# A change to a kernel

A Trainium2 kernel in raw Bass. Each change is traced through the code before it is run; then its result is given, and at the end why.

## The inputs

From the reference program:

~~~python
D_MODEL = 1024
BATCH = 1
SEQ = 512
DEPTH = 2
HEAD_DIM = 64
HEADS_A = 8
VDIM_A = 2 * HEAD_DIM
WIDTH_A = HEADS_A * VDIM_A
DILATED_GROUPS = ((128, 1), (512, 4), (2048, 16))
N_GROUPS_B = 3
HEADS_PER_GROUP_B = 4
HEADS_B = N_GROUPS_B * HEADS_PER_GROUP_B
WIDTH_B = HEADS_PER_GROUP_B * HEAD_DIM
D_FF = 4 * D_MODEL
ROPE_THETA = 500000.0
ROT_FRACTION = 4
Q_BLOCK = 128
EPS = 1e-6
NEG_INF = -1e30
Q_A_COLS = HEADS_A * 2 * HEAD_DIM
K_A_COLS = HEADS_A * 2 * HEAD_DIM
V_A_COLS = HEADS_A * VDIM_A
QKV_B_COLS = HEADS_B * HEAD_DIM
GATE_COLS = 2 * D_MODEL
IN_COLS = Q_A_COLS + K_A_COLS + V_A_COLS + 3 * QKV_B_COLS + GATE_COLS
IN_SPLITS = (
    Q_A_COLS,
    Q_A_COLS + K_A_COLS,
    Q_A_COLS + K_A_COLS + V_A_COLS,
    Q_A_COLS + K_A_COLS + V_A_COLS + QKV_B_COLS,
    Q_A_COLS + K_A_COLS + V_A_COLS + 2 * QKV_B_COLS,
    Q_A_COLS + K_A_COLS + V_A_COLS + 3 * QKV_B_COLS,
)
DEPTH_2 = 1
GRID_W = 64
CTX_LEN = 256
N_MOD = 6
MLA_HEADS = 4
MLA_NOPE = 128
def setup_inputs(seed=0):
    out = dict(first_inputs(seed))
    for name, value in second_inputs(seed + 1).items():
        if name != "x":
            out[name + "_2"] = value
    return out
def setup_inputs(seed=0):
    import zlib
    import numpy as np
    out = dict(_drawn_inputs(seed))
    spreads = {}
    factors = {'norm_mix_g': 8.0,
     'norm_mlp_g': 2.691,
     'qk_gain_a': 8.0,
     'lambda_a': 8.0,
     'subln_g_a': 8.0,
     'qk_gain_b': 8.0,
     'gate_bias': 8.0,
     'ctx_2': 6.885,
     'c_ctx_2': 3.566,
     'b_ada_2': 8.0,
     'g_norm1_2': 32.764,
     'g_cq_2': 47.748,
     'w_uq_2': 4.277,
     'g_ckv_2': 56.733,
     'g_qn_2': 42.21,
     'g_kn_2': 45.189,
     'conv_qk_2': 21.878,
     'b_igate_2': 64.0,
     'b_fgate_2': 4.682,
     'g_mlstm_2': 64.0,
     'g_norm2_2': 64.0}
    for name, (base, spread) in spreads.items():
        noise = np.random.default_rng([zlib.crc32(name.encode()), seed]).standard_normal(out[name].shape)
        drawn = base * np.exp(spread * noise) if base else spread * noise
        out[name] = __import__('jax').numpy.asarray(drawn.astype(out[name].dtype))
    for name, factor in factors.items():
        out[name] = (out[name] * factor).astype(out[name].dtype)
    return out
~~~

## The kernel

This version passes the check below. Parts that the changes do not touch are left out, as marked.

~~~python
from contextlib import ExitStack, contextmanager
import numpy as np
import concourse.bass as bass
from concourse import mybir
F32 = mybir.dt.float32
F32R = mybir.dt.float32r
I32 = mybir.dt.int32
U32 = mybir.dt.uint32
BF16 = mybir.dt.bfloat16
ACT = mybir.ActivationFunctionType
ALU = mybir.AluOpType
X = mybir.AxisListType.X
# ... lines 13 to 21 left out
HEADS_A = 8
# ... lines 23 to 80 left out
def bank(ps, i, n=BANK):
# ... lines 82 to 92 left out
A_FIRST, B_FIRST = 24, 88
A_STEPS, B_STEPS = HEADS_A * TB, 4 * TB
# ... lines 95 to 183 left out
def mix_stage(nc, M, V, E, d, layer, norm):
    s = V.small
    names = ([f"raw_here{n}" for n in range(RAWS)] +
             ["hi_done", "lo_dve", "lo_pool", "tile_used", "unit_done", "freed_even", "freed_odd", "squared", "summed",
              "rooted", "roped", "qk_turned", "turned", "o_turned", "ob_turned", "turned_back", "scored", "peaked", "exped",
              "weighed", "valued", "o_taken", "o_squared", "o_ms", "o_rooted", "o_normed", "z_ready", "b_taken", "ob_high",
# ... lines 190 to 192 left out
    with stage(nc, *names) as (block, *sems):
        raw_here = sems[:RAWS]
        (hi_done, lo_dve, lo_pool, tile_used, unit_done, freed_even, freed_odd, squared, summed,
         rooted, roped, qk_turned, turned, o_turned, ob_turned, turned_back, scored, peaked, exped,
         weighed, valued, o_taken, o_squared, o_ms, o_rooted, o_normed, z_ready, b_taken, ob_high,
# ... lines 198 to 225 left out
        def _(sp):
# ... lines 227 to 230 left out
            for i in range(TILES):
# ... lines 232 to 238 left out
                elif i < GATE_TILE:
# ... lines 240 to 251 left out
        @block.gpsimd
        def _(pool):
            for i in LATE:
                n = width(i)
                pool.wait_ge(hi_done, i + 1)
                pool.tensor_tensor(V.w[:, LO, i % SLOTS_W, 0:n], V.raw[:, i % RAWS, 0:n], V.w[:, HI, i % SLOTS_W, 0:n],
                                   ALU.subtract).then_inc(lo_pool, 1)
            add_squares(pool, squares, total, sq_made, sq_added)
        @block.tensor
        def _(pe):
            back = 0
            qk_back = {}
            def group(u, k):
                kind, _, _, b = unit_kind(u)
                if k == 0 and u >= 6:
                    pe.wait_ge(freed[u % 2], u // 2 if u >= 10 else u // 2 - 1 if u >= 8 else 1)
                if kind == "G":
                    i = u
                    if k == 0:
                        pe.wait_ge(*lo_count(i))
                    for n, (x, y) in enumerate(PASSES):
                        last = pe.matmul(proj(u), V.w[:, x, i % SLOTS_W, k * P:(k + 1) * P], M.H[:, y, k],
                                         start=k + n == 0, stop=k == KB - 1 and n == 2)
                else:
                    i = u // 4 * 4 + k // 2
                    if b == 0 and k % 2 == 0:
                        pe.wait_ge(*lo_count(i))
                    n_cols = width(i) // 2
                    for n, (x, y) in enumerate(PASSES):
                        last = pe.matmul(proj(u, n_cols), M.H[:, x, k, b * P:(b + 1) * P],
                                         V.w[:, y, i % SLOTS_W, k % 2 * n_cols:(k % 2 + 1) * n_cols],
                                         start=k + n == 0, stop=k == KB - 1 and n == 2)
                    if b == 3 and k % 2 == 1 and k < KB - 1:
                        last.then_inc(tile_used, 1)
                if k == KB - 1:
                    last.then_inc(unit_done, 1)
            def a_scores(n):
                h, b = a_step(n)
                if n >= 2:
                    pe.wait_ge(exped, 2 * (n - 1))
                if n % 16 == 0:
                    pe.wait_ge(turned_back, qk_back[12 * (n // 16) + 7])
                q, k = V.aq[n // 16], V.ak[n // 16]
                for c in range(2):
                    last = pe.matmul(bank(M.ps, 2 + 2 * (n % 2) + c), q[c * 64:(c + 1) * 64, h % 4, b * P:(b + 1) * P],
                                     k[c * 64:(c + 1) * 64, h % 4, :], start=True, stop=True)
                last.then_inc(scored, 1)
            def b_scores(n):
                pair, hh, b = b_step(n)
                rows = slice(hh * 64, hh * 64 + 64)
                o = (2 + 2 * (n % 2)) * BANK
                if n >= 2:
                    pe.wait_ge(peaked, A_STEPS + n - 1)
                else:
                    pe.wait_ge(exped, 2 * A_STEPS)
                if n % 8 == 0:
                    pe.wait_ge(turned_back, qk_back[24 + 12 * pair + 7])
                q, k = V.bq[pair], V.bk[pair]
                pe.matmul(M.ps[:, o:o + T], q[rows, 0, b * P:(b + 1) * P], k[rows, 0, :], start=True, stop=True)
                for g in (1, 2):
                    last = pe.matmul(M.ps[:, o + T + (g - 1) * P:o + T + g * P], q[rows, g, b * P:(b + 1) * P],
                                     k[rows, g, b * P:(b + 1) * P], start=True, stop=True)
                last.then_inc(scored, 1)
            def a_turns(n):
                pe.wait_ge(weighed, n + 1)
                for c in range(TB):
                    last = pe.transpose(M.ps[:, SIX + c * P:SIX + (c + 1) * P], V.wa[:, n % 2, c * P:(c + 1) * P],
                                        M.ident[:, :])
                last.then_inc(turned, 1)
            def b_turns(n):
                pe.wait_ge(exped, 2 * A_STEPS + n + 1)
                pe.wait_ge(o_taken, A_STEPS)
                if n:
                    pe.wait_ge(b_taken, n)
                for c in range(6):
                    last = pe.transpose(M.ps[:, SIX + c * P:SIX + (c + 1) * P], V.pb[:, n % 2, c * P:(c + 1) * P],
                                        M.ident[:, :])
                last.then_inc(turned, 1)
            def a_values(n):
                h, b = a_step(n)
                if n >= 4:
                    pe.wait_ge(o_taken, n - 3)
                if n % 16 == 0:
                    pe.wait_ge(freed_even, (12 * (n // 16) + 12) // 2)
                    pe.wait_ge(freed_odd, (12 * (n // 16) + 12) // 2)
                for c in range(TB):
                    last = pe.matmul(M.ps[:, SEVEN + b * P:SEVEN + (b + 1) * P], V.waT[:, n % 2, c * P:(c + 1) * P],
                                     V.av[n // 16][:, c, h % 4 * P:(h % 4 + 1) * P], start=c == 0, stop=c == TB - 1)
                last.then_inc(valued, 1)
            def b_values(n):
                pair, hh, b = b_step(n)
                if n % 8 == 0:
                    pe.wait_ge(freed_even, (24 + 12 * pair + 12) // 2)
                    pe.wait_ge(freed_odd, (24 + 12 * pair + 12) // 2)
                o = SEVEN + 256 + n % 4 * 64
                for c in range(6):
                    g, kb = (0, c) if c < TB else (c - TB + 1, b)
                    last = pe.matmul(M.ps[:, o:o + 64], V.pbT[:, n % 2, c * P:(c + 1) * P],
                                     V.bv[pair][:, kb, g * P + hh * 64:g * P + hh * 64 + 64], start=c == 0, stop=c == 5)
                last.then_inc(valued, 1)
            pe.matmul(M.ps[:, SIX:SIX + 2], M.ones[:, :], M.lam[:, :], start=True, stop=True).then_inc(lam_summed, 1)
            for j in range(HALVES):
                first = A_FIRST if j < B_FIRST else B_FIRST
                n, odd = divmod(j - first, 2)
                in_a, in_b = A_FIRST <= j < B_FIRST, B_FIRST <= j < B_FIRST + 2 * B_STEPS
                if in_a and not odd:
                    if n == 0:
                        a_scores(0)
                    if n + 1 < A_STEPS:
                        a_scores(n + 1)
                if in_b and not odd:
                    if n == 0:
                        b_scores(0)
                    if n + 1 < B_STEPS:
                        b_scores(n + 1)
                if j < OPENING:
                    pe.wait_ge(h_ready, j + 1)
                    for b in range(TB):
                        group(b, j)
                else:
                    for kg in range(groups_until(j), groups_until(j + 1)):
                        group(kg // KB, kg % KB)
                if (in_a or in_b) and not odd:
                    if back:
                        pe.wait_ge(turned_back, back)
# ... lines 377 to 392 stand in the diff
                        pe.wait_ge(turned_back, back)
                    if in_b and n >= 10:
                        pe.wait_ge(ob_low, 1)
                    pe.wait_ge(roped, qk_count(u) + 1)
                    for c in range(4 if kind == "A" else 3):
                        last = pe.transpose(M.ps[:, SIX + c * P:SIX + (c + 1) * P],
                                            V.qn[:, qk_count(u) % 2, c * P:(c + 1) * P], M.ident[:, :])
                    last.then_inc(qk_turned, 1)
# ... lines 401 to 408 stand in the diff
                            last = pe.transpose(M.ps[:, SIX + c * P:SIX + (c + 1) * P], V.o[:, h % 2, c, :], M.ident[:, :])
                        last.then_inc(o_turned, 1)
                        back += 1
                    if j in (B_FIRST + 19, B_FIRST + 35):
                        pair = (j - B_FIRST - 19) // 16
                        pe.wait_ge(turned_back, back)
                        pe.wait_ge(b_taken, 8 * pair + 8)
                        for c in range(TB):
                            last = pe.transpose(M.ps[:, SIX + c * P:SIX + (c + 1) * P], V.o[:, pair, c, :], M.ident[:, :])
                        last.then_inc(ob_turned, 1)
            pe.wait_ge(ob_low, 2)
            for m in range(KB):
                u = WB_UNIT + m
                pe.wait_ge(freed[u % 2], u // 2)
                i = WB_TILE + m // 4
                if m % 4 == 0:
                    pe.wait_ge(*lo_count(i))
                for k in range(2):
                    at = (m % 4 * 2 + k) * P
                    for n, (x, y) in enumerate(PASSES):
                        last = pe.matmul(proj(u), V.w[:, x, i % SLOTS_W, at:at + P], V.ob[:, y, k],
                                         start=k + n == 0, stop=k == 1 and n == 2)
                last.then_inc(unit_done, 1)
            for m in range(KB):
                u = WA_UNIT + m
                pe.wait_ge(freed[u % 2], u // 2)
                i = WA_TILE + m
                pe.wait_ge(*lo_count(i))
                for k in range(KB):
                    if m == 0:
                        pe.wait_ge(oa_low, k + 1)
                    for n, (x, y) in enumerate(PASSES):
                        last = pe.matmul(proj(u), V.w[:, x, i % SLOTS_W, k * P:(k + 1) * P], M.H[:, y, k],
                                         start=k + n == 0, stop=k == KB - 1 and n == 2)
                last.then_inc(unit_done, 1)
            for m in range(KB):
                u = OUT_UNIT + m
                pe.wait_ge(freed[u % 2], u // 2)
                i = OUT_TILE + m
                pe.wait_ge(*lo_count(i))
                for k in range(KB):
                    if m == 0:
                        pe.wait_ge(y_ready, k + 1)
                    for n, (x, y) in enumerate(PASSES):
                        last = pe.matmul(proj(u), V.w[:, x, i % SLOTS_W, k * P:(k + 1) * P], V.y[y][:, k],
                                         start=k + n == 0, stop=k == KB - 1 and n == 2)
                last.then_inc(unit_done, 1)
            sum_squares(pe, M, bank(M.ps, 6), squares, total, sq_made, sq_added)
        @block.scalar
        def _(act):
            step = Steps(act, act_done)
            act.preload_act_table_set(LN_EXP)
            entry_root(act, step, M, V.norm, sums, root)
            def high_next(j):
                act.wait_ge(next_here[j], 16)
                act.copy(E.v[:, HI, j], E.tiles[:, j]).then_inc(next_high, 1)
            def square(m):
                u = OUT_UNIT + m
                act.wait_ge(freed[u % 2], u // 2 + 1)
                if m >= 3:
                    act.wait_ge(sq_added, m - 3 if m > 3 else 1)
                act.activation(squares[m % 3], M.x[:, m], ACT.Square).then_inc(sq_made, 1)
            def high(i):
                n = width(i)
                act.wait_ge(raw_here[i % RAWS], 16 * (i // RAWS + 1))
                was = i - SLOTS_W
                if was >= 0:
                    if was >= GATE_TILE:
                        act.wait_ge(unit_done, was + 1 if was < WB_TILE else (WB_UNIT + 4 * (was - WB_TILE) + 4
                                                                              if was < WA_TILE else was + 7))
                    elif was % 4 == 3:
                        act.wait_ge(unit_done, was + 1)
                    else:
                        act.wait_ge(tile_used, was // 4 * 3 + was % 4 + 1)
                act.copy(V.w[:, HI, i % SLOTS_W, 0:n], V.raw[:, i % RAWS, 0:n]).then_inc(hi_done, 1)
            def unit_first(u):
                kind, part, which, b = unit_kind(u)
                act.wait_ge(unit_done, u + 1)
                if kind == "G":
                    if u == GATE_UNIT:
                        act.wait_ge(valued, A_STEPS + 8)
                    if u == GATE_UNIT + 12:
                        act.wait_ge(valued, A_STEPS + 16)
# ... lines 492 to 516 left out
                kind, part, which, b = unit_kind(u)
                act.wait_ge(qk_turned, qk_count(u) + 1)
                if kind == "B" and b == 0:
                    act.wait_ge(valued, 16 * part + 16)
                if kind == "A":
                    dst, n, gain = (V.aq, V.ak)[which][part], 4, M.gcol[:, which:which + 1]
                else:
                    dst, n, gain = (V.bq, V.bk)[which][part], 3, M.gcol[:, 2 + which:3 + which]
                act.activation(dst[:, :, b * P:(b + 1) * P],
                               M.ps[:, SIX:SIX + n * P].rearrange("p (c t) -> p c t", c=n), ACT.Identity,
                               scale=gain).then_inc(turned_back, 1)
            def a_exp(n):
                h, b = a_step(n)
                act.wait_ge(peaked, n + 1)
                if n >= 2:
                    act.wait_ge(weighed, n - 1)
                for c in range(2):
                    at = h % 2 * 8 + b * 2 + c
                    act.activation(V.pa[:, n % 2, c], bank(M.ps, 2 + 2 * (n % 2) + c), ACT.Exp,
                                   bias=s["peak_a"][:, n % 2 * 2 + c:n % 2 * 2 + c + 1],
                                   accum_out=s["za"][:, at:at + 1]).then_inc(exped, 1)
            def b_exp(n):
                act.wait_ge(peaked, A_STEPS + n + 1)
                if n >= 2:
                    act.wait_ge(turned, A_STEPS + n - 1)
                    act.wait_ge(z_ready, n - 1)
                else:
                    act.wait_ge(weighed, A_STEPS)
                    act.wait_ge(turned, A_STEPS)
                act.activation(V.pb[:, n % 2], V.sb[:, n % 2], ACT.Exp, bias=s["peak_b"][:, n % 2:n % 2 + 1], scale=-1.0,
                               accum_out=s["zb"][:, n % 2:n % 2 + 1]).then_inc(exped, 1)
            def a_back(n):
                act.wait_ge(turned, n + 1)
                if n >= 2:
                    act.wait_ge(valued, n - 1)
                act.copy(V.waT[:, n % 2], bank(M.ps, 6)).then_inc(turned_back, 1)
            def b_back(n):
                act.wait_ge(turned, A_STEPS + n + 1)
                act.wait_ge(valued, A_STEPS + n - 1 if n >= 2 else A_STEPS)
                act.copy(V.pbT[:, n % 2], M.ps[:, SIX:SIX + W_B]).then_inc(turned_back, 1)
            def a_post(n):
                h, b = a_step(n)
                act.wait_ge(o_taken, n + 1)
                step(act.activation(s["sq_o"][:, :], V.o[:, h % 2, b, :], ACT.Square,
                                    accum_out=s["ssq_o"][:, h % 2 * 4 + b:h % 2 * 4 + b + 1]))
                if b == TB - 1:
                    act.sem_inc(o_squared, 1)
            def head_root(h):
                act.wait_ge(o_ms, h + 1)
                if h:
                    act.wait_ge(o_rooted, h)
                    act.wait_ge(o_normed, h)
                step(act.activation(s["ln_o"][:, :], s["ms"][:, 0:4], ACT.Ln, bias=M.eps[:, 0:1], scale=1.0 / 128))
                act.activation(s["rs_o"][:, :], s["ln_o"][:, :], ACT.Exp, scale=-0.5).then_inc(o_rooted, 1)
            def b_post(n):
                pair, hh, b = b_step(n)
                act.wait_ge(valued, A_STEPS + n + 1)
                act.wait_ge(z_ready, n + 1)
                if n % 8 == 0:
                    act.wait_ge(o_turned, HEADS_A - 1 + pair)
                o = SEVEN + 256 + n % 4 * 64
                act.activation(V.o[:, pair, b, hh * 64:hh * 64 + 64], M.ps[:, o:o + 64], ACT.Identity,
                               scale=s["rzb"][:, n % 2:n % 2 + 1]).then_inc(b_taken, 1)
            high(0)
            high(1)
            for k in range(KB):
                entry_high(act, M, V.norm, shift_col, k, h_scaled, h_high)
                if k in (1, 3, 5):
                    high(2 + k // 2)
            act.wait_ge(lam_summed, 1)
            act.activation(M.lam[:, :], M.ps[:, SIX:SIX + 2], ACT.Exp).then_inc(lam_exped, 1)
            for j in range(HALVES + 1):
                first = A_FIRST if j <= B_FIRST else B_FIRST
                n, odd = divmod(j - first, 2)
                in_a, in_b = A_FIRST <= j < B_FIRST, B_FIRST <= j < B_FIRST + 2 * B_STEPS
                if j >= 20:
# ... lines 593 to 600 stand in the diff
                    if j in (B_FIRST + 20, B_FIRST + 36):
                        pair = (j - B_FIRST - 20) // 16
                        act.wait_ge(ob_turned, pair + 1)
                        act.copy(V.ob[:, HI, pair], bank(M.ps, 6)).then_inc(ob_high, 1)
                for u in chained(j):
                    unit_first(u)
                if j < 20:
                    for u in back_before(j):
                        unit_back(u)
                if not odd:
                    if in_a:
                        if n == 0:
                            a_exp(0)
                        if n + 1 < A_STEPS:
                            a_exp(n + 1)
                    if in_b:
                        m = (j - B_FIRST) // 2
                        if m == 0:
# ... lines 619 to 626 stand in the diff
                    unit_root(u)
                for i in due(j):
                    high(i)
                if not odd:
                    if in_a:
# ... lines 632 to 639 stand in the diff
                act.sem_inc(opened, 1)
            act.wait_ge(unit_done, WB_UNIT)
            for k in range(KB):
                act.copy(M.H[:, HI, k], V.oa[:, k]).then_inc(oa_high, 1)
            high(WB_TILE + SLOTS_W)
            for m in range(KB, 2 * KB):
                act.wait_ge(freed[m % 2], (GATE_UNIT + m) // 2 + 1)
                step(act.activation(V.gate[m], V.gate[m], ACT.Sigmoid))
                act.sem_inc(opened, 1)
            high(WB_TILE + 1 + SLOTS_W)
            for m in range(KB):
                high(WA_TILE + SLOTS_W + m)
                act.wait_ge(mixed, m + 1)
                act.copy(V.y[HI][:, m], V.qn[:, m % 2]).then_inc(y_high, 1)
            for i in range(WA_TILE + SLOTS_W + KB, TILES):
                high(i)
                square(i - WA_TILE - SLOTS_W - KB)
            for m in range(TILES - WA_TILE - SLOTS_W - KB, KB):
                if m < 7:
                    high_next(m - 3)
                square(m)
        @block.vector
        def _(dve):
            step = Steps(dve, dve_done)
            def low(i):
                if i in LATE:
                    return
                n = width(i)
                dve.wait_ge(hi_done, i + 1)
                dve.tensor_tensor(V.w[:, LO, i % SLOTS_W, 0:n], V.raw[:, i % RAWS, 0:n], V.w[:, HI, i % SLOTS_W, 0:n],
                                  ALU.subtract).then_inc(lo_dve, 1)
            def unit_sum(u):
                if not is_qk(u):
                    return
                heads = 8 if unit_kind(u)[0] == "A" else 6
                ssq, _ = slot(u)
                dve.wait_ge(squared, qk_count(u) + 1)
                dve.tensor_reduce(ssq[:, 0:heads], V.sq[:, 0:heads * 64].rearrange("p (h d) -> p h d", d=64), X,
                                  ALU.add).then_inc(summed, 1)
            def unit_rope(u):
                if not is_qk(u):
                    return
                kind, part, which, b = unit_kind(u)
                heads = 8 if kind == "A" else 6
                table = which if kind == "A" else 2 + which
                at = qk_count(u)
                ssq, rs = slot(u)
                ssq, rs = ssq[:, 0:heads], rs[:, 0:heads]
                dve.wait_ge(rooted, at + 1)
                refine(step, dve, rs, ssq, 1.0 / 64, s["work"][:, 0:heads])
                if at >= 2:
                    dve.wait_ge(qk_turned, at - 1)
                q = V.qn[:, at % 2, 0:heads * 64].rearrange("p (h d) -> p h d", d=64)
                dve.tensor_tensor(q, proj(u, heads * 64).rearrange("p (h d) -> p h d", d=64),
                                  rs.unsqueeze(2).broadcast_to([P, heads, 64]), ALU.mult).then_inc(freed[u % 2], 1)
                dve.wait_ge(freed[u % 2], u // 2 + 1)
                if at:
                    dve.wait_ge(roped, at)
                cc = M.CC[:, table, b].unsqueeze(1).broadcast_to([P, heads, 16])
                ss = M.SS[:, table, b]
                t1 = s["t1"][:, 0:heads * 16].rearrange("p (h d) -> p h d", d=16)
                t2 = s["t2"][:, 0:heads * 16].rearrange("p (h d) -> p h d", d=16)
                step(dve.tensor_tensor(t1, q[:, :, 0:16], cc, ALU.mult))
                for x in range(2):
                    step(dve.tensor_tensor(t2[:, :, x * 8:x * 8 + 8], q[:, :, 8 - x * 8:16 - x * 8],
                                           ss[:, x * 8:x * 8 + 8].unsqueeze(1).broadcast_to([P, heads, 8]), ALU.mult))
                dve.tensor_tensor(q[:, :, 0:16], t1, t2, ALU.add).then_inc(roped, 1)
            def a_peak(n):
                dve.wait_ge(scored, n + 1)
                if n >= 2:
                    dve.wait_ge(exped, 2 * (n - 1))
                src = M.ps[:, (2 + 2 * (n % 2)) * BANK:(4 + 2 * (n % 2)) * BANK]
                dve.tensor_reduce(s["peak_a"][:, n % 2 * 2:n % 2 * 2 + 2], src.rearrange("p (c k) -> p c k", c=2), X,
                                  ALU.max, negate=True).then_inc(peaked, 1)
            def b_peak(n):
                dve.wait_ge(scored, A_STEPS + n + 1)
                if n >= 2:
                    dve.wait_ge(exped, 2 * A_STEPS + n - 1)
                elif n == 0:
                    dve.wait_ge(mask_here, 16)
                    dve.wait_ge(weighed, A_STEPS)
                o = (2 + 2 * (n % 2)) * BANK
                dve.tensor_tensor_reduce(V.sb[:, n % 2], M.ps[:, o:o + W_B], V.mask[:, n % TB], 1.0, 3.0e38, ALU.add, ALU.min,
                                         accum_out=s["peak_b"][:, n % 2:n % 2 + 1]).then_inc(peaked, 1)
            def a_weigh(n):
                h, b = a_step(n)
                at = h % 2 * 8 + b * 2
                dve.wait_ge(exped, 2 * n + 2)
                if n:
                    dve.wait_ge(weighed, n)
                step(dve.reciprocal(s["r"][:, 0:1], s["za"][:, at + 1:at + 2]))
                step(dve.tensor_scalar(s["r"][:, 1:2], s["za"][:, at:at + 1], M.nlam[:, 0:1], s["r"][:, 0:1],
                                       ALU.mult, ALU.mult))
                if n >= 2:
                    dve.wait_ge(turned, n - 1)
                dve.scalar_tensor_tensor(V.wa[:, n % 2], V.pa[:, n % 2, 1], s["r"][:, 1:2], V.pa[:, n % 2, 0],
                                         ALU.mult, ALU.add).then_inc(weighed, 1)
            def b_inverse(n):
                dve.wait_ge(exped, 2 * A_STEPS + n + 1)
                if n >= 2:
                    dve.wait_ge(b_taken, n - 1)
                dve.reciprocal(s["rzb"][:, n % 2:n % 2 + 1], s["zb"][:, n % 2:n % 2 + 1]).then_inc(z_ready, 1)
            def a_take(n):
                h, b = a_step(n)
                dve.wait_ge(valued, n + 1)
                if n >= 8 and b == 0:
                    dve.wait_ge(o_turned, h - 1)
                dve.tensor_copy(V.o[:, h % 2, b, :], M.ps[:, SEVEN + b * P:SEVEN + (b + 1) * P]).then_inc(o_taken, 1)
            def head_mean(h):
                z0 = s["za"][:, h % 2 * 8:h % 2 * 8 + 8].rearrange("p (b c) -> p b c", c=2)[:, :, 0]
                dve.wait_ge(o_squared, h + 1)
                step(dve.reciprocal(s["rz0"][:, :], z0))
                step(dve.tensor_tensor(s["ms"][:, 0:4], s["ssq_o"][:, h % 2 * 4:h % 2 * 4 + 4], s["rz0"][:, :], ALU.mult))
                dve.tensor_tensor(s["ms"][:, 0:4], s["ms"][:, 0:4], s["rz0"][:, :], ALU.mult).then_inc(o_ms, 1)
            def head_norm(h):
                dve.wait_ge(o_rooted, h + 1)
                refine(step, dve, s["rs_o"][:, :], s["ms"][:, 0:4], 1.0 / 128, s["work_o"][:, :])
                step(dve.tensor_tensor(s["rs_o"][:, :], s["rs_o"][:, :], s["rz0"][:, :], ALU.mult))
                dve.tensor_tensor(V.o[:, h % 2], V.o[:, h % 2], s["rs_o"][:, :].unsqueeze(2).broadcast_to([P, TB, P]),
                                  ALU.mult).then_inc(o_normed, 1)
            def late_sum(n):
                if n == 0:
                    dve.wait_ge(M.late_here[1], 16)
                dve.wait_ge(M.late_here[0], 16 * (n + 1))
                dve.tensor_tensor_reduce(V.late[:, :], V.late[:, :], V.late_row[:, :], 1.0, 0.0, ALU.mult,
                                         ALU.add, accum_out=M.mod[:, SOON + n, 0:1]).then_inc(late_used, 1)
                if n == late_sums - 1:
                    dve.wait_ge(late_used, late_sums)
                    at, wide = COLS["ada_b"]
                    step(dve.tensor_tensor(M.mod[:, SOON:wide, 0], M.mod[:, SOON:wide, 0], M.cols[:, at + SOON:at + wide],
                                           ALU.add))
            def low_next(j):
                dve.wait_ge(next_high, j + 1)
                dve.tensor_tensor(E.v[:, LO, j], E.tiles[:, j], E.v[:, HI, j], ALU.subtract).then_inc(next_low, 1)
            step(dve.scalar_tensor_tensor(M.gs[:, :], scale_col, 1.0, g_col, ALU.add, ALU.mult))
            entry_rows(dve, step, M, V.norm, sums, shift_col, root, h_scaled, h_plain, h_high, h_ready)
            dve.wait_ge(lam_exped, 1)
            step(dve.tensor_tensor(M.nlam[:, :], M.lam[:, 1:2], M.lam[:, 0:1], ALU.subtract))
            at, wide = COLS["lam_init"]
            step(dve.tensor_tensor(M.nlam[:, :], M.nlam[:, :], M.cols[:, at:at + 1], ALU.subtract))
            done = 0
            for j in range(HALVES + 1):
                odd = j % 2
# ... lines 783 to 790 stand in the diff
                        if n + 1 < A_STEPS:
                            a_peak(n + 1)
                        if n == 0:
                            a_weigh(0)
                    if in_b:
                        if n == 0:
                            b_peak(0)
                        if n + 1 < B_STEPS:
                            b_peak(n + 1)
                        if n == 0:
                            b_inverse(0)
# ... lines 802 to 807 stand in the diff
                    unit_sum(u)
                for i in due(j):
                    low(i)
                if odd and j < 20 and done < late_sums:
                    late_sum(done)
                    done += 1
                for u in chained(j):
                    unit_rope(u)
                if j in (B_FIRST + 20, B_FIRST + 36):
# ... lines 817 to 826 stand in the diff
            for m in range(KB):
                u = WB_UNIT + m
                dve.wait_ge(unit_done, u + 1)
                dve.wait_ge(opened, m + 1)
                dve.tensor_tensor(V.gate[m], V.gate[m], proj(u), ALU.mult).then_inc(freed[u % 2], 1)
                dve.wait_ge(oa_high, m + 1)
                dve.tensor_tensor(M.H[:, LO, m], V.oa[:, m], M.H[:, HI, m], ALU.subtract).then_inc(oa_low, 1)
            low(WB_TILE + SLOTS_W)
            low(WB_TILE + 1 + SLOTS_W)
            for m in range(KB):
                u = WA_UNIT + m
                low(WA_TILE + SLOTS_W + m)
                dve.wait_ge(unit_done, u + 1)
                dve.wait_ge(opened, KB + m + 1)
                dve.tensor_tensor(V.gate[KB + m], V.gate[KB + m], proj(u), ALU.mult).then_inc(freed[u % 2], 1)
                dve.wait_ge(freed[u % 2], u // 2 + 1)
                if m >= 2:
                    dve.wait_ge(y_ready, m - 1)
                elif m == 0:
                    dve.wait_ge(qk_turned, qk_count(GATE_UNIT))
                dve.tensor_tensor(V.qn[:, m % 2], V.gate[KB + m], V.gate[m], ALU.add).then_inc(mixed, 1)
                dve.wait_ge(y_high, m + 1)
                dve.tensor_tensor(V.y[LO][:, m], V.qn[:, m % 2], V.y[HI][:, m], ALU.subtract).then_inc(y_ready, 1)
            for m in range(KB):
                u = OUT_UNIT + m
                dve.wait_ge(unit_done, u + 1)
                dve.scalar_tensor_tensor(M.x[:, m], proj(u), M.mod[:, 2 * KB + m, 0:1], M.x[:, m], ALU.mult,
                                         ALU.add).then_inc(freed[u % 2], 1)
                if WA_TILE + SLOTS_W + KB + m < TILES:
                    low(WA_TILE + SLOTS_W + KB + m)
                elif m < 7:
                    low_next(m - 3)
def add_squares(pool, squares, total, sq_made, sq_added, tiles=range(1, KB - 1)):
    for m in tiles:
        pool.wait_ge(sq_made, m + 1)
        if m > 1:
            pool.wait_ge(sq_added, m - 1)
        pool.tensor_tensor(total, squares[0] if m == 1 else total, squares[m % 3], ALU.add).then_inc(sq_added, 1)
def sum_squares(pe, M, out, squares, total, sq_made, sq_added):
    pe.wait_ge(sq_added, KB - 2)
    pe.matmul(out, M.ones[:, :], total, start=True, stop=False)
    pe.wait_ge(sq_made, KB)
    pe.matmul(out, M.ones[:, :], squares[(KB - 1) % 3], start=False, stop=True)
def entry_places(nc, name, base, offset):
    def at(part, start, *shape):
        return nc.alloc_sbuf_tensor_at(f"{name}_{part}", [P, *shape], F32, offset=base + 1024 * (offset + start))
    N = Named()
    N.ln, N.rstd, N.work = at("ln", 0, T), at("rstd", 2, T), at("work", 4, T)
    N.tmp, N.raw = at("tmp", 6, 2, T), at("raw", 10, 2, T)
    return N
def entry_root(act, step, M, N, sums, root):
    step(act.activation(N.ln[:, :], sums, ACT.Ln, bias=M.eps[:, 0:1], scale=1.0 / D))
    act.activation(N.rstd[:, :], N.ln[:, :], ACT.Exp, scale=-0.5).then_inc(root, 1)
def entry_high(act, M, N, shift_col, k, scaled, h_high):
    act.wait_ge(scaled, k + 1)
    act.activation(M.H[:, HI, k], N.tmp[:, k % 2], ACT.Identity, bias=shift_col[:, k:k + 1],
                   scale=M.gs[:, k:k + 1]).then_inc(h_high, 1)
def entry_rows(dve, step, M, N, sums, shift_col, root, scaled, plain, h_high, h_ready):
    def scale(k):
        if k >= 2:
            dve.wait_ge(h_high, k - 1)
            dve.wait_ge(plain, k - 1)
        dve.tensor_tensor(N.tmp[:, k % 2], M.x[:, k], N.rstd[:, :], ALU.mult).then_inc(scaled, 1)
    dve.wait_ge(root, 1)
    refine(step, dve, N.rstd[:, :], sums, 1.0 / D, N.work[:, :])
    scale(0)
    for k in range(KB):
        dve.wait_ge(scaled, k + 1)
        if k >= 2:
            dve.wait_ge(h_ready, k - 1)
        dve.tensor_scalar(N.raw[:, k % 2], N.tmp[:, k % 2], M.gs[:, k:k + 1], shift_col[:, k:k + 1], ALU.mult,
                          ALU.add).then_inc(plain, 1)
        if k + 1 < KB:
            scale(k + 1)
        dve.wait_ge(plain, k + 1)
        dve.wait_ge(h_high, k + 1)
        dve.tensor_tensor(M.H[:, LO, k], N.raw[:, k % 2], M.H[:, HI, k], ALU.subtract).then_inc(h_ready, 1)
# ... lines 904 to 918 left out
def gated_mlp_stage(nc, M, E, u_tiles, v_tiles, first, groups, side, norm, sums_bank, next_cols=None, ctx=None):
# ... lines 920 to 923 left out
    with stage(nc, *[f"u_here{j}" for j in range(G)],
# ... lines 925 to 1051 left out
        def _(act):
# ... lines 1053 to 1082 left out
            def activations(g, more):
                for j in range(G):
# ... lines 1085 to 1091 left out
                    elif more:
# ... lines 1093 to 1116 left out
        def _(dve):
# ... lines 1118 to 1137 left out
            def scales(g, more, beside=None):
                for j in range(G):
# ... lines 1140 to 1146 left out
                    elif more:
# ... lines 1148 to 1753 left out
def attend_stage(nc, M, N, d):
# ... lines 1755 to 1784 left out
    with stage(nc, "raw_here0", "raw_here1", "raw_here2", "v_done", "v_copied", "q_done", "k_done", "q_sq", "k_sq",
# ... lines 1786 to 1825 left out
        def _(pe):
# ... lines 1827 to 1869 left out
            def chunk(c, i):
# ... lines 1871 to 1873 left out
                elif i == 1:
# ... lines 1875 to 2098 left out
        def _(dve):
# ... lines 2100 to 2159 left out
            def chunk(c, i):
                if i == 0:
                    open_combo(c)
                elif i < 7:
# ... lines 2164 to 2886 left out
def build(nc, d, out):
    with ExitStack() as ctx:
# ... lines 2889 to 2891 left out
        M.ps = ctx.enter_context(nc.psum_tensor("ps", [P, 8 * BANK], F32))
        M.side_here = [[ctx.enter_context(nc.semaphore(f"side_here{layer}_{j}")) for j in range(5)]
                       for layer in range(2)]
        M.kept = [ctx.enter_context(nc.semaphore(f"kept_{n}")) for n in ("even", "odd")]
# ... lines 2896 to 3059 left out
~~~

## The check

Each version is built for the chip and then run in the instruction-level simulator with its race detector on. The run must end, and the outputs must be finite and agree with the reference within bounds. A version can fail by a data race, a semaphore race, a deadlock, NaN or inf, wrong values, a read of memory that it has not written, or a refusal by the build. The simulator fills memory that was never written with NaN and refuses most reads of bytes that still belong to an earlier tile. The race detector takes semaphore waits and drains, with what follows from them, as order. Queue order serves between TensorE's matmuls and transposes, except in the row-tile case below; on another engine it does not order a compute instruction's write after an earlier compute instruction's read, whatever the distance. It also counts as data races, when nothing orders them, two engines on one PSUM bank and 32-partition quadrant, reads included; two matmuls from different row tiles of one tiling mode into one bank and quadrant; and two Pool instructions in which different Q7 cores both read or both write the same 16 partitions, the cores being counted from each operand's start partition. A wait on an engine's compute instruction covers its earlier compute instructions. Most reads of SBUF or PSUM bytes last written under another tensor's name are refused, padding included.

## Change 1, to the kernel above

~~~diff
--- before.py
+++ after.py
@@ -377,16 +377,17 @@
                     if in_b and 10 <= n:
                         pe.wait_ge(ob_low, 1)
                     if in_a:
+                        if n:
+                            a_values(n - 1)
                         a_turns(n)
                     else:
+                        if n == 0:
+                            a_values(A_STEPS - 1)
                         b_turns(n)
                     back += 1
-                if (in_a or in_b) and odd:
+                if in_b and odd:
                     pe.wait_ge(turned_back, back)
-                    if in_a:
-                        a_values(n)
-                    else:
-                        b_values(n)
+                    b_values(n)
                 for u in turned_after(j):
                     kind = unit_kind(u)[0]
                     if back:
@@ -401,8 +402,8 @@
                     back += 1
                     qk_back[u] = back
                 if j % 2 == 1:
-                    if j >= A_FIRST + 11 and (j - A_FIRST - 11) % 8 == 0 and (j - A_FIRST - 11) // 8 < HEADS_A:
-                        h = (j - A_FIRST - 11) // 8
+                    if j >= A_FIRST + 13 and (j - A_FIRST - 13) % 8 == 0 and (j - A_FIRST - 13) // 8 < HEADS_A:
+                        h = (j - A_FIRST - 13) // 8
                         pe.wait_ge(turned_back, back)
                         pe.wait_ge(o_normed, h + 1)
                         for c in range(TB):
@@ -593,8 +594,8 @@
                     for u in back_before(j):
                         unit_back(u)
                 if not odd:
-                    if j >= A_FIRST + 12 and (j - A_FIRST - 12) % 8 == 0 and (j - A_FIRST - 12) // 8 < HEADS_A:
-                        h = (j - A_FIRST - 12) // 8
+                    if j >= A_FIRST + 14 and (j - A_FIRST - 14) % 8 == 0 and (j - A_FIRST - 14) // 8 < HEADS_A:
+                        h = (j - A_FIRST - 14) // 8
                         act.wait_ge(o_turned, h + 1)
                         act.activation(V.oa[:, h], bank(M.ps, 6), ACT.Identity,
                                        scale=M.subln[:, 0:1]).then_inc(turned_back, 1)
@@ -619,8 +620,8 @@
                             b_exp(0)
                         if m + 1 < B_STEPS:
                             b_exp(m + 1)
-                    if A_FIRST < j <= B_FIRST:
-                        a_post((j - A_FIRST) // 2 - 1)
+                    if j > A_FIRST + 9 and (j - A_FIRST - 10) % 8 == 0 and (j - A_FIRST - 10) // 8 < HEADS_A:
+                        head_root((j - A_FIRST - 10) // 8)
                     if B_FIRST < j <= B_FIRST + 2 * B_STEPS:
                         b_post((j - B_FIRST) // 2 - 1)
                 for u in chained(j):
@@ -632,8 +633,8 @@
                         a_back(n)
                     if in_b:
                         b_back((j - B_FIRST) // 2)
-                elif j > A_FIRST + 8 and (j - A_FIRST - 9) % 8 == 0 and (j - A_FIRST - 9) // 8 < HEADS_A:
-                    head_root((j - A_FIRST - 9) // 8)
+                elif A_FIRST + 2 < j <= B_FIRST + 1:
+                    a_post((j - A_FIRST - 1) // 2 - 1)
             for m in range(KB):
                 act.wait_ge(freed[m % 2], (GATE_UNIT + m) // 2 + 1)
                 step(act.activation(V.gate[m], V.gate[m], ACT.Sigmoid))
@@ -783,8 +784,6 @@
                 in_a, in_b = A_FIRST <= j < B_FIRST, B_FIRST <= j < B_FIRST + 2 * B_STEPS
                 n = (j - (A_FIRST if in_a else B_FIRST)) // 2
                 if not odd:
-                    if A_FIRST < j <= B_FIRST:
-                        a_take((j - A_FIRST) // 2 - 1)
                     if in_a:
                         if n == 0:
                             a_peak(0)
@@ -802,6 +801,8 @@
                 else:
                     if in_a and n + 1 < A_STEPS:
                         a_weigh(n + 1)
+                    if A_FIRST + 2 < j <= B_FIRST + 1:
+                        a_take((j - A_FIRST - 1) // 2 - 1)
                     if in_b and n + 1 < B_STEPS:
                         b_inverse(n + 1)
                 for u in chained(j):
@@ -817,10 +818,10 @@
                     pair = (j - B_FIRST - 20) // 16
                     dve.wait_ge(ob_high, pair + 1)
                     dve.tensor_tensor(V.ob[:, LO, pair], bank(M.ps, 6), V.ob[:, HI, pair], ALU.subtract).then_inc(ob_low, 1)
-                if not odd and j > A_FIRST and (j - A_FIRST - 8) % 8 == 0 and 0 <= (j - A_FIRST - 8) // 8 < HEADS_A:
-                    head_mean((j - A_FIRST - 8) // 8)
                 if odd and j > A_FIRST + 8 and (j - A_FIRST - 9) % 8 == 0 and (j - A_FIRST - 9) // 8 < HEADS_A:
-                    head_norm((j - A_FIRST - 9) // 8)
+                    head_mean((j - A_FIRST - 9) // 8)
+                if not odd and j > A_FIRST + 9 and (j - A_FIRST - 10) % 8 == 0 and (j - A_FIRST - 10) // 8 < HEADS_A:
+                    head_norm((j - A_FIRST - 10) // 8)
                 if odd and j >= 20 and done < late_sums:
                     late_sum(done)
                     done += 1
~~~

### Trace

**Step 1, the hunks.**
- PE 377: in the A phase `a_values(n - 1)` now precedes `a_turns(n)` at even j. `a_values(A_STEPS - 1)` precedes `b_turns(0)`. The odd-j call stays for B only. Touches `V.waT`, bank 7 (SEVEN), `valued`, `o_taken`.
- PE 401: the o transposes move from j=35+8h to 37+8h (bank 6, `o_turned`).
- ACT 593: the `V.oa` activation moves from 36+8h to 38+8h.
- ACT 619: `head_root(h)` moves from odd 33+8h to even 34+8h; `a_post` leaves the even place.
- ACT 632: `a_post(m)` moves to odd j=27+2m, after `high`.
- DVE 783/802: `a_take(m)` moves from the start of j=26+2m to j=27+2m, after `a_weigh(m+2)`.
- DVE 817: `head_mean(h)` moves to 33+8h and `head_norm(h)` to 34+8h.

**Step 2, indices.** `A_STEPS` is 32, phase A is j=24..87 and B starts at 88. `a_values(m)` runs at 26+2m: m=0 at 26, m=15 at 56, m=31 at 88 through the `n == 0` branch. `a_take(m)`: (27+2m-25)//2-1 = m, with m=0 at 27 and m=31 at 89, the bound `B_FIRST + 1`. `a_post` has the same formula. h=0..7 is complete for each head part: `head_norm(7)` at 90, turns at 93, oa at 94. Every call happens once.

**Step 3, is `V.waT` ready for `a_values(n-1)`?** At j=24+2n the PE passes `if back: pe.wait_ge(turned_back, back)`, and `back` already counts `a_turns(n-1)`. `a_back(n-1)` on ACT is therefore complete. On reuse, `a_back(n)` for n>=2 waits `valued, n - 1`, so `a_values(n-2)` has read that slot; PE issued it at j=22+2n, before `a_turns(n)`. This closes without a cycle.

**Step 4, does anything stall at the A/B seam?** `b_turns(0)` waits `o_taken, A_STEPS`. `a_take(31)` is at DVE j=89, behind `b_peak(0)`, `b_peak(1)` and `b_inverse(0)`. The peaks need `b_scores(0)` and `b_scores(1)`, issued at the start of PE j=88. `b_inverse(0)` needs `b_exp(0)`, which waits `turned` and `weighed` at 32, both already reached. `a_values(31)` comes before `b_turns(0)`, so `valued` reaches 32. ACT's `b_back(0)` is the last thing of j=88 and waits on that turn. No cycle in the printed lines.

**Step 5, can `unit_back` deadlock?** For kind B, b=0 it waits `valued, 16 * part + 16`. `a_values(15)` moved from 55 to 56, behind a wait on `back`. A transpose of unit 24 at exactly j=55 would make a cycle. `turned_after` is left out, so this stays open and carries no verdict.

**Step 6, the head chain.** DVE j=33: `a_take(3)`, then `head_mean(0)` waiting `o_squared, 1`; ACT j=33 ends with `a_post(3)`, which waits `o_taken, 4`. The take precedes the mean on DVE, so it moves. ACT j=34 does `head_root(0)` after `a_exp(6)`, whose peak is issued on DVE after `head_mean(0)`. `head_norm(0)` then waits `o_rooted`. `rz0` is rewritten by `head_mean(1)` at 41: `o_squared, 2` comes from ACT after the oa activation of j=38, which waits `o_turned, 1`, which follows `o_normed, 1`. That is ordered. `V.o` slot reuse: `a_take(8)` at 43 waits `o_turned, 1`, made at PE 37. `b_post(0)` at ACT 90 waits `o_turned, 7`, made at PE 85. Closed.

**Step 7, bank 7: is `a_take(m)` ordered before `a_values(m+1)`?** Both touch all four quadrants of one bank, in different columns. The Trainium skill's PSUM page makes any TensorE write together with a VectorE read in the same bank and quadrant a collision, disjoint columns included. The only direct wait is `pe.wait_ge(o_taken, n - 3)`, which covers `a_take(n-4)`; for n<4 there is none.

Before the change the cover was indirect. `a_take(n-1)` came first in DVE j=24+2n, ACT's `a_post(n-1)` waited on it at the same j, and `a_back(n)` followed it on ACT. `a_values(n)` waited `turned_back` for that `a_back(n)`. This held even for n=31, where no further exp exists.

After the change, take m=13. `a_values(13)` is at PE j=52, `a_take(13)` at DVE 53, `a_post(13)` at ACT 53, `a_values(14)` at PE 54. The `a_back(14)` it needs stands at ACT j=52, before that `a_post`. The exp in front of it, `a_exp(15)`, waits `peaked, 16`, from DVE j=52, also before the take. The chain reaches only `a_take(12)`.

**Step 8, other waits of the PE before `a_values(m+1)`.** `a_scores(m+3)` at j=28+2m waits `exped, 2 * (m+2)`, that is `a_exp(m+1)`, from ACT j=24+2m: too early. `a_turns(m+2)` waits `weighed, m+3`, made by DVE j=29+2m after the take, but it now stands after the values. The earlier `weighed, m+2` is made at j=27+2m, directly before the take.

A `turned_back` target that includes the oa activation does cover some trips: j=38+8h lies after `a_post` of j=37+8h. So m=13 of step 7, whose next values are at j=54, is in fact covered. That example is corrected: the cases left are j=28+2m not equal to 38+8h.

A q/k transpose turned back at ACT j=28+2m would cover others. The V units, four in every twelve, have none: `unit_rope` returns for units that are not q/k, and `qk_back` holds only turned units. Such stretches span several steps. Within them units with b>0 have no `lo_count` wait, and a `freed` wait appears only at k==0, for the unit two back, which is usually finished some halves earlier.

The schedule helpers are left out, so the exact trip is not fixed. No printed wait ties every trip. A trip such as `a_values(13)` against `a_take(12)` at j=52 has only those occasional waits.

**Step 9, the last trip.** `a_values(31)` at j=88 against `a_take(30)` at DVE 87: `b_scores` waits `exped, 64` (ACT j=84) and `qk_back[31]`, and `back` includes `a_back(31)` at ACT 86, before `a_post(30)` at 87. `o_taken, A_STEPS` is waited on only afterwards, in `b_turns(0)`. These waits alone do not cover `a_take(30)`.

**Step 10, weighing.** Indices, the head chain and the seam hold. The moved take lost the ACT post that stood between it and the next values. The PE may write bank 7 for step m+1 while VectorE reads bank 7 for step m. The values would stay right because the columns differ, but the race detector should report the PSUM bank conflict. The `unit_back` stall is only possible. Forecast: a data race.

Verdict before the run: it fails with a data race (chance of passing: 10 in 100).

### Result

The version failed with a data race.

~~~text
PsumBankConflict: PSUM bank conflict (core 0): DVE READ(ps) and the earlier PE WRITE(ps) both use PSUM bank 7, partitions 0-31, and nothing orders them: the earlier instruction is PE instruction #398 and engine DVE is only synchronized with PE instructions through #370.
Prior Instruction I-1130 :  PE Matmult out=[dt.float32@ps_set+3712:[[4096, 128], [1, 128]]] in=[dt.float32@mix_av0_334_set+1536:[[2048, 128], [1, 128]], dt.float32@mix_waT_351_set+896:[[1024, 128], [1, 128]]] start_tensor_calc=False stop_tensor_calc=True tile_size=(128, 128) tile_position=(0, 0)  update:S[valued]++1
Current Instruction I-5551 : DVE TensorCopy wait:S[valued]>=1 out=[dt.float32@mix_o_357_set:[[1024, 128], [1, 128]]] in=[dt.float32@ps_set+3584:[[4096, 128], [1, 128]]]  update:S[o_taken]++1
Prior Instruction Traceback:
  File
~~~

## Trying a fix

Step 7 holds, for n<4: I-1130, last matmul of `a_values(1)` (PE #398, `ps`+3712), races `a_take(0)`, I-5551, reading `ps`+3584 after `valued` 1; DVE knows PE through #370. `a_values(n)` must wait `o_taken` n, covering every trip. The traceback is cut.

~~~diff
--- before.py
+++ after.py
@@ -330,6 +330,6 @@
             def a_values(n):
                 h, b = a_step(n)
-                if n >= 4:
-                    pe.wait_ge(o_taken, n - 3)
+                if n:
+                    pe.wait_ge(o_taken, n)
                 if n % 16 == 0:
                     pe.wait_ge(freed_even, (12 * (n // 16) + 12) // 2)
~~~

`a_take(n-1)` stands at DVE j=25+2n and `a_values(n)` at PE j=26+2n. The weigh before that take needs scores from PE j=24+2n, so no cycle shows in the printed lines. The seam is covered by `o_taken, A_STEPS` in `b_turns(0)`. The larger risk is a fault hidden so far: `b_scores(0)` now precedes `a_values(31)`, and buffer overlays and `turned_after` are left out. A pass is likely. Chance of passing: 84 in 100.

The patched version passed the check.

The run confirms that `a_values(n)` waiting for `a_take(n-1)` ends the conflict without a deadlock, and that no second fault behind it fails the check; the patched version was not run on a chip. It cures the fault. It takes from the PE the write of bank 7 while the preceding take still reads it, which is the fault itself. The moved calls stay. The guard `if n:` also covers step 9's last trip, though no run tested that trip alone.

## Why change 1 failed

The deciding rule is that two engines may not use one PSUM bank and quadrant unordered, disjoint columns or not. It comes from the check's text and the Trainium skill's PSUM page. Before the change `a_take(n-1)` and `a_post(n-1)` stood before `a_back(n)`, so `turned_back` carried the order. The page measured `PSUM_COLLISION` and wrong data for colliding reads, so on a chip an overlap of the two accesses can raise that error and give the take wrong data.

The trace in hindsight. The forecast of a data race was right, and step 7 decided it: the reported pair is one of its trips with n<4.

Step 8 is false twice. "`weighed, m+3`, made by DVE j=29+2m after the take": `a_weigh(m+2)` runs at 27+2m, directly before the take. "The earlier `weighed, m+2` is made at j=27+2m": it is made at 25+2m. The gap stands either way. Step 10's "The values would stay right because the columns differ" does not hold for a chip: the PSUM page measured wrong data for colliding reads at disjoint columns too.

Step 8's stretches without q/k turns rest on left-out helpers. The message settles only that the trip from `a_take(0)` to `a_values(1)` is uncovered. Step 5's possible stall is settled by the patched version, which keeps that placement and ends in the simulator.

To carry over. When a PSUM access is moved past an instruction whose semaphore carried its order to another engine, recheck which wait orders it against that engine's accesses to the same bank and quadrant, even in other columns. Here the access was a VectorE read, moved later past the ScalarE instruction that TensorE waits on.
